# A change to a kernel

A Trainium2 kernel in Tile for eight cores. Each change is traced through the code before it is run; then its result is given, and at the end why.

## The inputs

From the reference program:

~~~python
D_MODEL = 1024
BATCH = 1
SEQ = 512
DEPTH = 1
GRID_W = 64
CTX_LEN = 256
F32 = jnp.float32
NORM_EPS = 1e-6
HG_HEADS = 4
HG_HEAD_DIM = 128
HG_WIDTH = HG_HEADS * HG_HEAD_DIM
HG_CHUNK = 32
HG_EXP_CLIP = 30.0
AT_HEADS = 8
AT_KV_HEADS = 2
AT_HEAD_DIM = 64
AT_GROUP = AT_HEADS // AT_KV_HEADS
AT_Q_BLOCK = 128
ROPE_THETA = 10000.0
HY_WIDTH = 512
HY_EMB_DIM = 33
HY_BANDS = (HY_EMB_DIM - 1) // 2
HY_FILTER_WIDTH = 64
HY_INNER = 2
HY_FAST_DECAY = 0.3
HY_SLOW_DECAY = 1.5
HY_TARGET = 1e-2
D_FF = 2816
SPLIT_SIZES = (HG_WIDTH, HG_WIDTH, HG_WIDTH, HG_WIDTH, HG_WIDTH,
               AT_HEADS * AT_HEAD_DIM, AT_KV_HEADS * AT_HEAD_DIM, AT_KV_HEADS * AT_HEAD_DIM,
               3 * HY_WIDTH, 3 * D_MODEL)
D_IN = sum(SPLIT_SIZES)
SPLIT_POINTS = tuple(sum(SPLIT_SIZES[:i + 1]) for i in range(len(SPLIT_SIZES) - 1))
kernel_name = "hybrid_dit_hgrn2_gqa_hyena_ctxprefix"
~~~

The reference program's inputs, by name, type and shape, before any split over the cores:

~~~text
x: bfloat16 [1, 512, 1024]
c: bfloat16 [1, 1024]
ctx: bfloat16 [1, 256, 1024]
c_ctx: bfloat16 [1024]
w_ada: bfloat16 [1, 1024, 6144]
b_ada: bfloat16 [1, 6144]
g_pre_mix: bfloat16 [1, 1024]
g_post_mix: bfloat16 [1, 1024]
g_pre_ffn: bfloat16 [1, 1024]
g_post_ffn: bfloat16 [1, 1024]
w_in: bfloat16 [1, 1024, 7936]
hg_lower_bounds: bfloat16 [1, 2, 512]
hg_norm: bfloat16 [1, 128]
q_norm: bfloat16 [1, 64]
k_norm: bfloat16 [1, 64]
hy_conv_w: bfloat16 [1, 3, 1536]
hy_conv_b: bfloat16 [1, 1536]
hy_w1: bfloat16 [1, 33, 64]
hy_b1: bfloat16 [1, 64]
hy_wi: bfloat16 [1, 2, 64, 64]
hy_bi: bfloat16 [1, 2, 64]
hy_freq: bfloat16 [1, 64]
hy_w_last: bfloat16 [1, 64, 1024]
hy_bias: bfloat16 [1, 512]
w_oa: bfloat16 [1, 512, 1024]
w_ob: bfloat16 [1, 512, 1024]
w_oc: bfloat16 [1, 512, 1024]
w_out: bfloat16 [1, 1024, 1024]
w_up: bfloat16 [1, 1024, 5632]
ffn_conv_w: bfloat16 [1, 3, 5632]
ffn_conv_b: bfloat16 [1, 5632]
w_down: bfloat16 [1, 2816, 1024]
~~~

## The kernel

This version passes the check below. Parts that the changes do not touch are left out, as marked.

~~~python
import math
import ml_dtypes
import numpy as np
import concourse.bass as bass
from concourse import mybir
F32 = mybir.dt.float32
BF = mybir.dt.bfloat16
U8 = mybir.dt.uint8
AF = mybir.ActivationFunctionType
OP = mybir.AluOpType
GROUPS = [list(range(8))]
EPS = 1e-6
L = 512
ds = bass.ds
def input_shard_spec():
    c8 = ("core_a", "core_b", "hbm")
    return {
        "w_oa": (None, None, c8),
        "w_ob": (None, None, c8),
        "w_oc": (None, None, c8),
        "w_down": (None, c8, None),
    }
def _tables():
# ... lines 24 to 32 left out
    sel = np.zeros((128, 2, 4, 128), np.float32)
# ... lines 34 to 43 left out
    rows = L // 64
    row = np.repeat(np.arange(rows), 64).astype(np.float32)
    col = np.tile(np.arange(64), rows).astype(np.float32)
# ... lines 47 to 73 left out
    pair = (np.arange(128)[:, None] % 32 == np.arange(128)[None, :] % 32).astype(np.float32)
# ... lines 75 to 89 left out
def kernel(tc, ins, outs, dbg=None):
    nc = tc.nc
    T = {k: nc.inline_tensor(v, name="tab_" + k) for k, v in _tables().items()}
# ... lines 93 to 96 left out
    sp, act, pool, dve, pe = nc.sync, nc.scalar, nc.gpsimd, nc.vector, nc.tensor
# ... lines 98 to 101 left out
    ):
        def S(name, shape, dt=BF):
            return sb.tile(list(shape), dt, name=name)
        def temps(tag, bufs):
            return lambda name, shape, dt=BF: wk.tile(list(shape), dt, name=name, tag=tag, bufs=bufs)
        VH, VT, VY = temps("th", 4), temps("ta", 5), temps("ty", 4)
        def banks(tag, bufs):
            return lambda shape, dt=F32: psp.tile(list(shape), dt, name=tag, tag=tag, bufs=bufs)
        PA, PS, PC = banks("pa", 2), banks("ps", 2), banks("pc", 2)
        PB = lambda shape, dt=F32: PS([128, 1024], F32)
        def gather(dst, src_, stream, whole=None):
            with tc.collective(
                replica_groups=GROUPS, shared_outs=[dst if whole is None else whole], sems=1, stream=stream
            ) as cc:
                n = cc.remote_dma_broadcast_einops(dst, src_, remote_sem=cc.sems[0], repeat="R p f -> S p R f")
                cc.wait_inc(cc.sems[0], n, acquire=[dst if whole is None else whole])
        def dump(name, ap):
            if dbg is not None:
                dbg(nc, name, ap)
        ident = S("ident", [128, 128])
        VA = S("VA", [16, 128])
        VB = S("VB", [10, 128])
        VB2 = S("VB2", [28, 128])
        vh = S("vh", [128, 28], F32)
        VC = S("VC", [4, 64])
        VC2 = S("VC2", [17, 64])
        VD = S("VD", [8, 384])
        x = S("x", [128, 6, 1024])
        ada1 = S("ada1", [128, 8, 256])
# ... lines 131 to 143 left out
        cf = S("cf", [128, 12 + 128], F32)
# ... lines 145 to 161 left out
        def load(out_, in_, lag=2):
            d = sp.dma_start(out=out_, in_=in_)
            if len(big) >= lag:
                tc.add_manual_dep(
                    d.ins,
                    big[-lag].ins.name,
                    mybir.DependencyInfo(mybir.DependencyClass.Sync, mybir.DependencyReason.DATA),
                    reason="few loads in flight",
                )
            big.append(d)
        xo = wo2[0:96, 0, :]
        g0 = act.preload_act_table_set("natural_log_exp_and_others")
        sp.dma_start(out=xo[0:64], in_=ins["x"][0, ds(pid * 64, 64), :])
# ... lines 175 to 182 left out
        sp.dma_start(out=VA[0:8, :], in_=ins["c"][0].rearrange("(k p) -> k p", p=128))
        sp.dma_start(out=VA[8:16, :], in_=ins["c_ctx"].rearrange("(k p) -> k p", p=128))
        sp.dma_start(out=ada1[:], in_=w_ada[:, :, ds(pid * 256, 256)])
        sp.dma_start(out=VB[0:8, :], in_=ins["g_pre_mix"][0].rearrange("(k p) -> k p", p=128))
        sp.dma_start(out=VB[8:10, :], in_=ins["b_ada"][0, ds(pid * 256, 256)].rearrange("(j c) -> j c", c=128))
        def win(out_, col, n):
            load(out_, w_in[:, :, ds(col, n)])
# ... lines 190 to 196 left out
        sp.dma_start(out=VC2[13:14, :], in_=ins["q_norm"][0:1, :])
        sp.dma_start(out=VC2[14:15, :], in_=ins["k_norm"][0:1, :])
        sp.dma_start(out=VC2[15:17, :], in_=ins["hg_norm"][0].rearrange("(h c) -> h c", h=2))
# ... lines 200 to 206 left out
        sp.dma_start(out=VC2[12:13, :], in_=ins["hy_bias"][0:1, ds(pid * 64, 64)])
        sp.dma_start(out=mask[:], in_=T["mask"][:, :, :])
        sp.dma_start(out=cf[:], in_=T["cf"][:, :])
# ... lines 210 to 213 left out
        sp.dma_start(out=decay[:], in_=T["decay"][:, :, ds(pid * 64, 64)])
# ... lines 215 to 217 left out
        sp.dma_start(out=tht[:], in_=T["th"][ds(pid, 1), :, :].rearrange("a p c -> (a p) c"))
        sp.dma_start(out=ropeq[:], in_=T["rope"][:, :, ds(th * 256, 256)])
        sp.dma_start(out=ropek[:], in_=T["rope"][0:64, :, :])
        sp.dma_start(out=cb[:, 0:512], in_=T["cb"][:, 128:640])
# ... lines 222 to 230 left out
        sp.dma_start(out=VB2[4:12, :], in_=ins["g_post_mix"][0].rearrange("(k p) -> k p", p=128))
        sp.dma_start(out=VB2[12:20, :], in_=ins["g_pre_ffn"][0].rearrange("(k p) -> k p", p=128))
        sp.dma_start(out=VB2[20:28, :], in_=ins["g_post_ffn"][0].rearrange("(k p) -> k p", p=128))
# ... lines 234 to 259 left out
        sel = cb[:, 512:1536].rearrange("p (j g b) -> p j g b", j=2, g=4)
        gate = [None]
        inphase = []
        def order(inst, after):
            tc.add_manual_dep(
                inst.ins,
                after.ins.name,
                mybir.DependencyInfo(mybir.DependencyClass.NoSync, mybir.DependencyReason.DATA),
                reason="table",
            )
        def phase(setname):
            g = act.preload_act_table_set(setname)
            for i_ in inphase:
                order(g, i_)
            inphase.clear()
            inphase.append(g)
            gate[0] = g
        def ACT(*a, **k):
            r = act.activation(*a, **k)
            if gate[0] is not None:
                order(r, gate[0])
            inphase.append(r)
            return r
        def sigmoids(f, k, z):
            n_ = z.shape[-1]
            t_ = wk.tile([128, 2, 256], F32, name="tnh", tag="ty", bufs=4)
            tv_ = t_[:] if len(z.shape) == 3 else t_[:, 0, :]
            ACT(tv_, z, AF.Tanh, scale=0.5)
            dve.tensor_scalar(f, tv_, 0.5, 0.5, OP.mult, OP.add)
            act.activation(k, tv_, AF.Identity, bias=half[:], scale=-0.5)
        def rstd_from(out_ap, in_ap, n):
            ACT(out_ap, in_ap, AF.Ln, bias=epst[0 : out_ap.shape[0], :], scale=1.0 / n)
            ACT(out_ap, out_ap, AF.Exp, scale=-0.5)
# ... lines 293 to 319 left out
            def xgather(g):
                gather(xa[:, g].rearrange("p r k t -> p r (k t)"), xt[:, g].rearrange("p k t -> p (k t)"), "x%d" % g, xa[:, g])
# ... lines 322 to 350 left out
        tc.add_manual_dep(
            big[fw].ins,
            pi.ins.name,
            mybir.DependencyInfo(mybir.DependencyClass.Sync, mybir.DependencyReason.DATA),
            reason="behind the gathers",
        )
        gs1 = S("gs1", [128, 8, 2], F32)
        with tc.high_priority():
            gsi = dve.scalar_tensor_tensor(
                gs1[:], mall[:, 8:16, :], 1.0, vb[:, 0:8].unsqueeze(2).to_broadcast([128, 8, 2]), OP.add, OP.mult
            )
            hx = S("hx", [128, 8, 768])
            for k in range(8):
# ... lines 364 to 366 left out
                lastd = dve.tensor_scalar(
# ... lines 368 to 371 left out
                    OP.mult,
                    OP.add,
                )
                xc_ = hx[:, k, 512:768].rearrange("p (r t) -> p r t", r=8)
                if k % 2:
                    act.activation(xc_, xk[:, :, 64:96], AF.Identity, bias=mall[:, k, 1:2], scale=gs1[:, k, 1:2])
                else:
                    pool.tensor_scalar(xc_, xk[:, :, 64:96], gs1[:, k, 1:2], mall[:, k, 1:2], OP.mult, OP.add)
        dump("hx", hx[:])
        def proj(out_ap, lhs, rhs):
            mm = [pe.matmul(out_ap, lhs(k), rhs(k), start=k == 0, stop=k == 7) for k in range(8)]
            return mm[0], mm[-1]
# ... lines 384 to 386 left out
        allx = lambda k: hx[:, k, 0:512]
        bk = PC([128, 4], BF)
        order(pe.transpose(bk[0:64, 0:4], VC[:, :], ident[0:4, 0:4]), lastm)
        vc = S("vc", [64, 4], F32)
        order(dve.tensor_copy(vc[:], bk[0:64, 0:4]), modi)
        frs = S("frs", [64, 1], F32)
        dve.tensor_scalar(frs[:], vc[:, 3:4], 1.0 / (2 * math.pi), None, OP.mult)
        order(dve.tensor_copy(hw1[:], hw1b[:]), modi)
        order(dve.tensor_copy(hwi[:], hwib[:]), modi)
        MAGIC = 12582912.0
        hall = S("hall", [64, 8, 64])
        curs = [zT[:]]
        def fstep(j):
            cur = curs[0]
            b = PC([64, 64])
            pe.matmul(b[:], hw1[:] if j == 0 else hwi[:, j - 1, :], cur, start=True, stop=True)
            y = wk.tile([64, 64], F32, name="fy", tag="fy", bufs=2)
            yi = dve.tensor_scalar(y[:], b[:], vc[:, j : j + 1], frs[:], OP.add, OP.mult)
            if j > 0:
                order(yi, (gsi, mid)[j - 1])
            kf = wk.tile([64, 64], F32, name="fk", tag="fk", bufs=1)
            dve.tensor_scalar(kf[:], y[:], MAGIC, MAGIC, OP.add, OP.subtract)
            dve.tensor_tensor(y[:], y[:], kf[:], OP.subtract)
            h_ = S("fh%d" % j, [64, 64], F32 if j < 2 else BF)
            ACT(h_[:], y[:], AF.Sin, scale=2 * math.pi * (1 - 1e-6))
            curs[0] = h_[:]
            if j == 2:
                gather(hall[:], curs[0], "filt")
        for j in range(3):
            fstep(j)
# ... lines 417 to 419 left out
        def alt(tile_ap, m, lo, hi, slot_stride=256):
            base = tile_ap[:, 0, lo:hi]
            return bass.AP(
                base.tensor, base.offset, [list(base.ap[0]), [2 * m, (hi - lo) // (2 * m)], [slot_stride + m, 2], [1, m]]
            )
        b = PA([128, 2, 256])
        bctx = PC([128, 2, 256])
        prev = None
        for g in range(2):
            for bb_, rhs_ in ((b, own), (bctx, ctxr)):
                fst, lst = proj(bb_[:, g, :], lambda k: w5[:, k, 1 + g, :], rhs_)
                if prev is not None:
                    order(fst, prev)
                prev = lst
        sigmoids(Tf[:], Kt[:], b[:])
# ... lines 435 to 438 left out
        fst, lastq = proj(bq[:], lambda k: w5[:, k, 0, :], own)
        order(fst, prev)
        q0 = S("q0", [128, 256])
        dve.tensor_copy(q0[:], bq[:])
        dve.tensor_tensor(Qt[:, 0, :], bq[:], Tf[:, 1, :], OP.mult)
        dve.tensor_tensor(Qt[:, 1, :], bq[:], Tf[:, 0, :], OP.mult)
        K0 = S("K0", [128, 256])
        dve.tensor_tensor(K0[:], Kt[:, 0, :], Kt[:, 1, :], OP.add)
        AT = S("AT", [128, 6, 256])
        atdiag = bass.AP(AT[:].tensor, AT[:].offset, [list(AT[:].ap[0]), [384, 2], [1, 128]])
        b = PA([128, 2, 128])
        for c in range(2):
            pe.matmul(b[:, c, :], K0[:, c * 128 : c * 128 + 128], q0[:, c * 128 : c * 128 + 128], start=True, stop=True)
        dve.tensor_copy(atdiag, b[:])
        Tms = [Tf]
        lvq = [None]
        def level(l):
# ... lines 456 to 458 left out
            if l < 7:
                b = PA([128, 2, 128])
                for c in range(2):
                    for e in range(2):
                        pe.matmul(
                            b[:, c, :].rearrange("p (a e m) -> p a e m", e=2, m=m)[:, :, e, :],
                            Kt[:, 1 - e, c * 128 : c * 128 + 128],
                            Qt[:, e, c * 128 : c * 128 + 128].rearrange("p (a e m) -> p a e m", e=2, m=m)[:, :, e, :],
                            start=True,
                            stop=True,
                        )
            else:
                b = PA([128, 2, 128])
                pe.matmul(b[:, 0, :], Kt[:, 0, 0:128], Qt[:, 1, 128:256], start=True, stop=True)
                pe.matmul(b[:, 1, :], Kt[:, 1, 128:256], Qt[:, 0, 0:128], start=True, stop=True)
            kv = alt(Kt[:], m, 0, 256)
            qv = alt(Qt[:], m, 0, 256)
# ... lines 476 to 480 left out
            if l < 7:
                pool.tensor_tensor(kv, kv, kt_in, OP.mult)
                dve.copy_predicated(
                    atdiag, mask[:, l, :].unsqueeze(1).to_broadcast([128, 2, 128]), b[:]
                )
                Tn = S("T%d" % (l + 1), [128, 2, nb // 2], F32)
                tv = Tm[:].rearrange("p s (a e) -> p s a e", e=2)
                dve.tensor_tensor(Tn[:], tv[:, :, :, 0], tv[:, :, :, 1], OP.mult)
                Tms[0] = Tn
            else:
                act.copy(AT[:, 0, 128:256], b[:, 0, :])
                act.copy(AT[:, 1, 0:128], b[:, 1, :])
        level(0)
        b = PC([128, 256])
        fst, lasto = proj(b[:], lambda k: w5[:, k, ds(2 - th, 1), :].rearrange("p a c -> p (a c)"), oth)
        order(fst, lastq)
        fo = VH("fo", [128, 256], F32)
        ko = VH("ko", [128, 256], F32)
        sigmoids(fo[:], ko[:], b[:])
        load(wo2[:], w_o[:, 6:8, :])
        for q in range(3):
            load(x[:, 2 * q : 2 * q + 2, :], w_o[:, 2 * q : 2 * q + 2, :])
        sp.dma_start(
            out=VD[0:6, 0:352],
            in_=ins["ffn_conv_w"][0].rearrange("t (a c) -> (t a) c", a=2)[:, ds(pid * 352, 352)],
        )
        sp.dma_start(
            out=VD[6:8, 0:352],
            in_=ins["ffn_conv_b"][0].rearrange("(a c) -> a c", a=2)[:, ds(pid * 352, 352)],
# ... lines 510 to 514 left out
        load(cb[:, 512:1536], T["cb"][:, 640:1664])
        for i, n in enumerate((128, 128, 96)):
            load(wdn[0:n, i, :], ins["w_down"][0, i * 128 : i * 128 + n, :])
        t1 = PS([128, 2, 512])
        t2 = PS([128, 2, 512])
        bqa, bkx = t1[:, 0, 0:256], t1[:, 1, :]
        bkc = t2[0:64, 0, 0:256]
        bk = PC([128, 20], BF)
        bt = PC([128, 5])
        for hf_ in range(2):
            hp = slice(hf_ * 64, hf_ * 64 + 64)
            pe.transpose(bk[hp, 0:15], VC2[0:15, :], ident[0:15, 0:15])
            pe.matmul(bt[hp, 0:4], VC2[:, :], ident[0:17, 1 + hf_ : 11 + hf_ : 3], start=True, stop=True)
            pe.matmul(bt[hp, 4:5], VC2[:, :], ident[0:17, 15 + hf_ : 16 + hf_], start=True, stop=True)
        v2 = S("v2", [128, 15], F32)
        wx0 = S("wx0", [128, 5], F32)
        act.copy(v2[:], bk[:, 0:15])
        act.copy(wx0[:], bt[:])
        hyd, qn, kn = (v2[:, i : i + 1] for i in (12, 13, 14))
        kn8 = S("kn8", [128, 1], F32)
        act.mul(kn8[:], kn, 0.125)
        fst, _ = proj(bkx, lambda k: wkx[:, k, :], allx)
        order(fst, lasto)
        level(1)
        proj(bqa, lambda k: w5[:, k, 4, :], own)
        proj(bkc, lambda k: wkx[:, k, 0:64], ctxr)
        level(2)
        bz = PC([128, 256])
        proj(bz[:], lambda k: w5[:, k, 3, :], own)
        zs = S("zs", [128, 256], F32)
# ... lines 545 to 549 left out
        act.mul(kz[:, 0:512], bkx[0:64, :], kn8[0:64, :])
        z0 = S("z0", [128, 514])
        h2_ = slice(64, 128)
        dve.memset(z0[h2_, 0:514:513], 0.0)
        dve.tensor_copy(z0[h2_, 1:513], bkx[h2_, :])
        sqq = VT("sqq", [128, 256])
        sqk = VT("sqk", [64, 768])
        act.activation(sqq[:], bqa, AF.Square)
        act.activation(sqk[:, 0:512], bkx[0:64, :], AF.Square)
        act.mul(kz[:, 512:768], bkc, kn8[0:64, :])
        act.activation(sqk[:, 512:768], bkc, AF.Square)
        qzr = VT("qzr", [128, 2, 256])
        for s in range(2):
# ... lines 563 to 568 left out
        def vt(i2):
            b = PC([128, 2, 192])
            for i in range(2):
                t0 = (i2 * 2 + i) * 128
                for k in range(8):
                    pe.matmul(b[:, i, :], hx[:, k, t0 : t0 + 128], wv[:, k, :], start=k == 0, stop=k == 7)
            act.copy(vall[:, 2 * i2 : 2 * i2 + 2, :], b[:])
        vt(0)
        level(4)
        bsq = t2[:, 1, 0:256]
        pe.matmul(bsq, bones[:], sqq[:], start=True, stop=True)
        t3 = PS([128, 1024])
        pe.matmul(t3[:, 0:512], ones[0:64, :], sqk[:, 0:512], start=True, stop=True)
        pe.matmul(t3[:, 512:768], ones[0:64, :], sqk[:, 512:768], start=True, stop=True)
        rq = VT("rq", [128, 256], F32)
        rk = S("rk", [128, 768], F32)
        rstd_from(rq[:], bsq, 64)
        rstd_from(rk[:], t3[:, 0:768], 64)
        vt(1)
        level(5)
# ... lines 589 to 595 left out
        for s in range(2):
            pe.matmul(t5[:, 0:512], perm[0:64, 2 + s, :], kzr[:, s, :], start=s == 0, stop=s == 1)
        pe.matmul(t5[:, 512:768], perm[0:64, 2, :], kz[:, 512:768], start=True, stop=True)
        dve.tensor_tensor(krT[:], t5[:, 0:768], rk[:], OP.mult)
        b = PC([128, 4, 128])
        for i in range(4):
            pe.matmul(b[:, i, :], hall[:, 2 * i : 2 * i + 2, :].rearrange("a r t -> a (r t)"), wl[:].rearrange("a g c -> a (g c)"), start=True, stop=True)
        hf = VY("hf", [128, 4, 2, 64], F32)
        for g in range(2):
            dve.tensor_tensor(hf[:, :, g, :], b[:, :, g * 64 : g * 64 + 64], decay[:], OP.mult)
        hsd = S("hsd", [128, 4, 2, 64])
        dve.tensor_tensor(hsd[:, :, 0, :], hf[:, :, 0, :], hf[:, :, 1, :], OP.add)
        dve.tensor_tensor(hsd[:, :, 1, :], hf[:, :, 0, :], hf[:, :, 1, :], OP.subtract)
        kr_ = S("kfr", [128, 4, 64], F32)
# ... lines 610 to 612 left out
        level(6)
        zb = zero1[:].to_broadcast([128, 256])
        def scan_suffix(slot, f):
            order(dve.tensor_tensor_scan(PSc[:, slot, 0:256][:, ::-1], f[:, ::-1], zb, 1.0, OP.mult, OP.add), lvq[0])
        def scan_prefix(slot, f):
            dve.tensor_tensor_scan(PSc[:, slot, 1:257], f, zb, 1.0, OP.mult, OP.add)
        scan_suffix(0, fc[:, 0, :])
        scan_prefix(1, fc[:, 1, :])
# ... lines 621 to 623 left out
        Ko = S("Ko", [128, 2, 256])
        pool.tensor_tensor(Kc[:, 0, :], kc[:, 0, :], PSc[:, 0, 1:257], OP.mult)
        pool.tensor_tensor(Kc[:, 1, :], kc[:, 1, :], PSc[:, 1, 0:256], OP.mult)
        pool.tensor_tensor(Ko[:, 0, :], ko[:], PSc[:, 2, 1:257], OP.mult)
        pool.tensor_tensor(Ko[:, 1, :], ko[:], PSc[:, 3, 0:256], OP.mult)
        cq = S("cq", [128, 2], F32)
        dve.scalar_tensor_tensor(
            cq[:], tht[:, ::-1], PSc[:, 2, 0:1], tht[:], OP.mult, OP.add
        )
        def kd(ft):
            b = PC([128, 2, 128])
            for cs in range(2):
                for i in range(4):
# ... lines 637 to 643 left out
            t1 = wk.tile([128, 2, 64], F32, name="kt", tag="kt", bufs=2)
            act.activation(t1[:, 0, :], b[:, 1, 0:64], AF.Copy, scale=cf[:, 4 + ft : 5 + ft])
            act.activation(t1[:, 1, :], b[:, 1, 64:128], AF.Copy, scale=cf[:, 8 + ft : 9 + ft])
            dve.scalar_tensor_tensor(
                kr_[:, ft, :], b[:, 0, 0:64], cf[:, ft : ft + 1], t1[:, 0, :], OP.mult, OP.add
            )
            dve.scalar_tensor_tensor(
                ki_[:, 0, ft, :], b[:, 0, 64:128], cf[:, 4 + ft : 5 + ft], t1[:, 1, :], OP.mult, OP.add
            )
        level(7)
        mneg = S("mneg", [128, 4], F32)
        psm = S("psm", [128, 4], F32)
        PT = S("PT", [128, 4, 6, 128])
# ... lines 657 to 660 left out
        def score2(i):
            for j in range(2):
                stiles[2 * i + j] = PS([128, 1024])
            for sl in (slice(0, 512), slice(512, 768)):
                for j in range(2):
                    hp = slice(64 * j, 64 * j + 64)
                    mm = pe.matmul(
                        stiles[2 * i + j][:, sl],
                        qrT[hp, i * 128 : i * 128 + 128],
                        krT[hp, sl],
                        start=True,
                        stop=True,
                    )
        def soft(t):
            st = stiles[t]
            dve.reduce_max(mneg[:, t : t + 1], st[:, 0:768], axis=mybir.AxisListType.X, negate=True)
            ACT(pbf[t][:], st[:, 0:768], AF.Exp, bias=mneg[:, t : t + 1], accum_out=psm[:, t : t + 1])
            dve.reciprocal(psm[:, t : t + 1], psm[:, t : t + 1])
        def ptr(t):
            i, j = t // 2, t % 2
            b = PA([128, 6, 128], BF)
            for c in range(6):
                lastptr[0] = pe.transpose(b[:, c, :], pbf[t][:, c * 128 : c * 128 + 128], ident[:])
            if t % 2:
                act.copy(PT[:, t], b[:])
            else:
                dve.tensor_copy(PT[:, t], b[:])
        pvs = {}
        lastpv = [None]
        def pv(t):
            b = PA([128, 64])
            for c in range(6):
                lastpv[0] = pe.matmul(b[:], PT[:, t, c, :], vall[:, c, 128:192], start=c == 0, stop=c == 5)
            ob = wk.tile([128, 64], BF, name="ob", tag="ob", bufs=4)
            dve.tensor_scalar(ob[:], b[:], psm[:, t : t + 1], None, OP.mult)
            pvs[t] = ob
        gz = S("gz", [128, 3, 512])
        gt = gz
        behind = [None]
        gps = [None]
        def gate_z(g):
            if g == 0:
                b = PC([128, 512])[:]
            else:
                if g == 1:
                    gps[0] = PS([128, 2, 512])
                b = gps[0][:, g - 1, :]
            fst, _ = proj(b, lambda k: wg[:, k, g, :], allx)
            if behind[0] is not None:
                order(fst, behind[0])
            ACT(gz[:, g, :], b, AF.Tanh, scale=0.5)
        dgx = S("dgx", [128, 3, 128])
        dg0 = S("dg0", [128, 3, 64])
        for t_ in range(3):
            dve.tensor_scalar(dgx[:, t_, :], ident[:], wx0[:, t_ : t_ + 1], None, OP.mult)
            dve.tensor_scalar(dg0[h2_, t_, :], ident[h2_, 64:128], v2[h2_, 3 * t_ : 3 * t_ + 1], None, OP.mult)
        zx = S("zx", [128, 514])
        dve.memset(zx[:, 0:514:513], 0.0)
        score2(0)
        bxv = PC([128, 512])
        proj(bxv[:], lambda k: wxv[:, k, :], allx)
        act.copy(zx[:, 1:513], bxv[:])
        Qc = S("Qc", [128, 2, 256])
        for s in range(2):
            dve.tensor_scalar(Qc[:, s, :], Qt[:, s, :], cq[:, s : s + 1], None, OP.mult)
        b = PA([128, 2, 256])
        for c in range(2):
            pe.matmul(
                b[:, c, :],
                Ko[:, ds(1 - th, 1), c * 128 : c * 128 + 128].rearrange("p a c -> p (a c)"),
                Qt[:, ds(th, 1), :].rearrange("p a c -> p (a c)"),
                start=True,
                stop=True,
            )
        act.copy(AT[:, 2:4, :], b[:])
        b = PA([128, 2, 256])
        for c in range(2):
            pe.matmul(b[:, c, :], Kc[:, 0, c * 128 : c * 128 + 128], Qc[:, 1, :], start=True, stop=False)
            pe.matmul(b[:, c, :], Kc[:, 1, c * 128 : c * 128 + 128], Qc[:, 0, :], start=False, stop=True)
        dve.tensor_copy(AT[:, 4:6, :], b[:])
        dump("AT", AT[:])
        soft(0)
        b = PC([128, 512])
        for t_ in range(3):
            pe.matmul(b[:], dgx[:, t_, :], zx[:, t_ : t_ + 512], start=t_ == 0, stop=t_ == 2)
        cvx = VY("cvx", [64, 512], F32)
        act.activation(cvx[:], b[0:64, :], AF.Identity, bias=wx0[0:64, 3:4])
        u = S("u", [64, 512])
        dve.scalar_tensor_tensor(u[:], b[64:128, :], wx0[64:128, 3:4], cvx[:], OP.add, OP.mult)
        soft(1)
        kd(0)
        bo = PA([128, 256])
        for n_, c in enumerate((0, 1, 2, 3, 4, 5)):
            if c < 2:
                lhs = vtok[:, ds(th * 2 + c, 1), :].rearrange("p a c -> p (a c)")
            elif c < 4:
                lhs = vtok[:, ds(2 - th * 2 + (c - 2), 1), :].rearrange("p a c -> p (a c)")
            else:
                lhs = vtok[:, c, :]
            pe.matmul(bo[:], lhs, AT[:, c, :], start=n_ == 0, stop=n_ == 5)
        sqo = VH("sqo", [128, 256])
        act.activation(sqo[:], bo[:], AF.Square)
        b = PA([128, 256])
        pe.matmul(b[:], ones[:], sqo[:], start=True, stop=True)
        rso = VH("rso", [128, 256], F32)
        rstd_from(rso[:], b[:], 128)
        og = VH("og", [128, 256], F32)
        dve.scalar_tensor_tensor(og[:], bo[:], wx0[:, 4:5], zs[:], OP.mult, OP.mult)
# ... lines 769 to 771 left out
        c_all = S("c_all", [128, 8, 256])
        a_all = ada1
        b_all = S("b_all", [128, 8, 256])
        gather(a_all[:], am[:], "a")
        phase("exp_and_others")
        ptr(0)
        pv(0)
        b = PC([128, 4, 64], BF)
        for i in range(4):
            pe.transpose(b[:, i, :], u[:, i * 128 : i * 128 + 128], ident[0:64, 0:64])
        uT = S("uT", [128, 4, 64])
        act.copy(uT[:], b[:])
        kd(1)
        gate_z(0)
# ... lines 786 to 792 left out
        dve.tensor_scalar(ki_[:, 1], ki_[:, 0], -1.0, None, OP.mult)
        b = PC([64, 512])
        for t_ in range(3):
            pe.matmul(b[:], dg0[h2_, t_, :], z0[h2_, t_ : t_ + 512], start=t_ == 0, stop=t_ == 2)
        cv0 = S("cv0", [64, 512], F32)
        act.activation(cv0[:], b[:], AF.Identity, bias=v2[0:64, 9:10])
        bU = PC([128, 2, 4, 64])
        for ft in range(4):
            for cs in range(2):
# ... lines 802 to 810 left out
        y2 = VY("y2", [128, 2, 4, 64], F32)
        dve.tensor_tensor(y1[:], bU[:], kr_[:].unsqueeze(1).to_broadcast([128, 2, 4, 64]), OP.mult)
        dve.tensor_tensor(y2[:, 0], bU[:, 1], ki_[:, 0], OP.mult)
        dve.tensor_tensor(y2[:, 1], bU[:, 0], ki_[:, 1], OP.mult)
        Y = S("Y", [128, 2, 4, 64])
        dve.tensor_tensor(Y[:], y1[:], y2[:], OP.add)
        ptr(2)
        pv(2)
        ptr(3)
        behind[0] = lastptr[0]
        gate_z(1)
        pv(3)
        b = PA([128, 256], BF)
        for t in range(4):
            j, i = t % 2, t // 2
            pe.transpose(b[64 * j : 64 * j + 64, i * 128 : i * 128 + 128], pvs[t][:], ident[:])
        bmi = act.copy(bm[:], b[:])
        inphase.append(bmi)
        dump("bm", bm[:])
        gather(b_all[:], bm[:], "b")
        by = PC([64, 512])
        for cs in range(2):
            for ft in range(4):
                lastby = pe.matmul(by[:], Y[:, cs, ft, :], dft[:, ft, cs, :], start=cs == 0 and ft == 0, stop=cs == 1 and ft == 3)
        ct = VY("ct", [128, 256], F32)
        cm = S("cm", [128, 256])
        for h in range(2):
            hp, ht = slice(64 * h, 64 * h + 64), slice(256 * h, 256 * h + 256)
            dve.scalar_tensor_tensor(ct[hp, :], u[:, ht], hyd[0:64, :], by[:, ht], OP.mult, OP.add)
            dve.tensor_tensor(cm[hp, :], ct[hp, :], cv0[:, ht], OP.mult)
        dump("cm", cm[:])
        gather(c_all[:], cm[:], "c")
        behind[0] = lastby
        gate_z(2)
        bk = PC([128, 28], BF)
        pe.transpose(bk[:], VB2[:], ident[0:28, 0:28])
        dve.tensor_copy(vh[:], bk[:])
        b = PC([128, 4])
        for j in range(4):
            for k in range(8):
                pe.matmul(
                    b[:, j : j + 1], ada2[:, k, j * 128 : j * 128 + 128], src[:, k, 0:1], start=k == 0, stop=k == 7
                )
        mod2 = S("mod2", [128, 4], F32)
        dve.tensor_tensor(mod2[:], b[:], vh[:, 0:4], OP.add)
        mall2 = S("mall2", [128, 32], F32)
        gather(mall2[:].rearrange("p (r j) -> p r j", r=8), mod2[:], "ada2", mall2[:])
        b = PC([128, 24], BF)
        for i, n_ in enumerate((128, 128, 96)):
            pe.transpose(b[0:n_, i * 8 : i * 8 + 8], VD[:, i * 128 : i * 128 + n_], ident[0:8, 0:8])
        vd = S("vd", [128, 24], F32)
        dve.tensor_copy(vd[:, 0:16], b[:, 0:16])
        dve.tensor_copy(vd[0:96, 16:24], b[0:96, 16:24])
        vdr = vd[:].rearrange("p (i r a) -> p i r a", i=3, r=4)
        b = PC([128, 8, 64], BF)
        for k in range(8):
            pe.transpose(b[:, k, :], xc[:, k * 128 : k * 128 + 128], ident[0:64, 0:64])
        xT = S("xT", [128, 8, 64])
        act.copy(xT[:], b[:])
        gm8 = S("gm8", [128, 8], F32)
        gs8 = S("gs8", [128, 8], F32)
        g5 = S("g5", [128, 8], F32)
        dve.scalar_tensor_tensor(gm8[:], mall2[:, 0:8], 0.5, vh[:, 4:12], OP.mult, OP.mult)
        dve.scalar_tensor_tensor(gs8[:], mall2[:, 16:24], 1.0, vh[:, 12:20], OP.add, OP.mult)
        dve.tensor_tensor(g5[:], mall2[:, 24:32], vh[:, 20:28], OP.mult)
        sh8 = mall2[:, 8:16]
        wvf = wv[:].rearrange("p k c -> p (k c)").rearrange("p (z k t) -> p z k t", z=3, k=8)
        GS, SH, x1 = wvf[:, 0], wvf[:, 1], wvf[:, 2]
        pool.tensor_copy(GS, gs8[:].unsqueeze(2).to_broadcast([128, 8, 64]))
        pool.tensor_copy(SH, sh8.unsqueeze(2).to_broadcast([128, 8, 64]))
        b = PC([128, 256])
        for j in range(2):
            dg = wk.tile([128, 4, 32], BF, name="dg", tag="dg", bufs=2)
            g5j = g5[:].rearrange("p (g j) -> p g j", j=2)[:, :, j]
            dve.tensor_copy(dg[:], g5j.unsqueeze(2).to_broadcast([128, 4, 32]))
            pe.matmul(
                b[:, j * 128 : j * 128 + 128], dg[:].rearrange("p g t -> p (g t)"), ident[:], start=True, stop=True
            )
        G5 = S("G5", [128, 256], F32)
        act.copy(G5[:], b[:])
        phase("natural_log_exp_and_others")
        ba = PA([128, 512])
        for k in range(4):
            pe.matmul(ba[:], woa[:, k, :], a_all[:, 2 * k : 2 * k + 2, :].rearrange("p a t -> p (a t)"), start=k == 0, stop=k == 3)
        bb = PA([128, 512])
        for k in range(4):
            pe.matmul(bb[:], wob[:, k, :], b_all[:, 2 * k : 2 * k + 2, :].rearrange("p a t -> p (a t)"), start=k == 0, stop=k == 3)
        bct = PS([128, 2, 512])
        bc = [bct[:, h, 0:256] for h in range(2)]
        for k in range(8):
            for h in range(2):
                hp = slice(64 * h, 64 * h + 64)
                lastc = pe.matmul(bc[h], woc[hp, k, :], c_all[hp, k, :], start=k == 0, stop=k == 7)
        def keep_warm(n, after):
            b = PC([128, 512])
            for _ in range(n):
                mm = pe.matmul(b[:], ident[:], hx[:, 0, 0:512], start=True, stop=True)
                order(mm, after)
                after = mm
            return after
        kw = keep_warm(8, lastc)
        m1 = VY("m1", [128, 512])
        m2 = VY("m2", [128, 512])
        m3 = VY("m3", [128, 512])
        mT = S("mT", [128, 512])
        dve.scalar_tensor_tensor(m1[:], gt[:, 0, :], 1.0, ba[:], OP.add, OP.mult)
        dve.scalar_tensor_tensor(m2[:], gt[:, 1, :], 1.0, bb[:], OP.add, OP.mult)
        dve.tensor_tensor(m1[:], m1[:], m2[:], OP.add)
        for h in range(2):
            ht = slice(256 * h, 256 * h + 256)
            dve.scalar_tensor_tensor(m3[:, ht], gt[:, 2, ht], 1.0, bc[h], OP.add, OP.mult)
        dve.tensor_tensor(
            mT[:].rearrange("p (s h t) -> p h s t", s=8, h=2),
            m1[:].rearrange("p (h s t) -> p h s t", s=8, h=2),
            m3[:].rearrange("p (h s t) -> p h s t", s=8, h=2),
            OP.add,
        )
        dump("mT", mT[:])
        ma = S("ma", [128, 8, 64])
        with tc.collective(replica_groups=GROUPS, shared_outs=[ma[:]], sems=1, stream="m") as cc:
            n = cc.remote_dma_broadcast_einops(
                ma[:], mT[:].rearrange("p (s t) -> p s t", s=8), remote_sem=cc.sems[0], rearrange="R p S t -> S p R t"
            )
            cc.wait_inc(cc.sems[0], n, acquire=[ma[:]])
        by2 = PA([128, 8, 64])
        for blk in range(8):
# ... lines 937 to 940 left out
        def over_ch(ap):
            return ap.unsqueeze(2).to_broadcast([128, 8, 64])
        def over_blk(ap):
            return ap.unsqueeze(1).to_broadcast([128, 8, 64])
        def tok_rstd(name, src_ap, sc):
            sq = VH(name + "q", [128, 8, 64])
            act.activation(sq[:], src_ap, AF.Square)
            b = PC([128, 64])
            for blk in range(8):
                lastn = pe.matmul(b[:], ones[:], sq[:, blk, :], start=blk == 0, stop=blk == 7)
            r = S(name, [128, 64], F32)
            rb = S(name + "b", [128, 64])
            ACT(r[:], b[:], AF.Ln, bias=epst[:], scale=sc / 1024)
            ACT(rb[:], r[:], AF.Exp, scale=-0.5)
            return rb, lastn
        r1, lastn = tok_rstd("r1", by2[:], 0.25)
        keep_warm(4, lastn)
        yg = VY("yg", [128, 8, 64])
        dve.tensor_tensor(yg[:], by2[:], over_ch(gm8[:]), OP.mult)
        x1m = VY("x1m", [128, 8, 64])
        dve.tensor_tensor(x1m[:], yg[:], over_blk(r1[:]), OP.mult)
        dve.tensor_tensor(x1, x1m[:], xT[:], OP.add)
        dump("x1", x1)
        r2, lastn = tok_rstd("r2", x1, 1.0)
        phase("silu_and_others")
        xg = VY("xg", [128, 8, 64])
        dve.tensor_tensor(xg[:], x1, GS, OP.mult)
        xn = VY("xn", [128, 8, 64])
        h2 = S("h2", [128, 2, 8, 32])
        h2a = dft[:].rearrange("p i s f -> p (i s f)").rearrange("p (h r f) -> p h r f", h=2, r=8)
        h2f = dft[:].rearrange("p i s f -> p (i s f)").rearrange("p (s k t) -> p s k t", s=16, k=8)
        with tc.collective(replica_groups=GROUPS, shared_outs=[h2a], sems=2, stream="h") as cc:
            nh = []
            for h in range(2):
                ht = slice(32 * h, 32 * h + 32)
                dve.tensor_tensor(
                    xn[:, :, ht], xg[:, :, ht], r2[:, ht].unsqueeze(1).to_broadcast([128, 8, 32]), OP.mult
                )
                dve.tensor_tensor(h2[:, h], xn[:, :, ht], SH[:, :, ht], OP.add)
                nh.append(
                    cc.remote_dma_broadcast_einops(
                        h2a[:, h], h2[:, h].rearrange("p k t -> p (k t)"), remote_sem=cc.sems[h], repeat="R p f -> S p R f"
                    )
                )
            for h in range(2):
                cc.wait_inc(cc.sems[h], nh[h], acquire=[h2a[:, h]])
        b = PC([128, 2, 256], BF)
        for h in range(2):
            for k in range(8):
                lastx = pe.transpose(
                    b[(k // 2) * 32 : (k // 2) * 32 + 32, h, (k % 2) * 128 : (k % 2) * 128 + 128],
                    x1[:, k, 32 * h : 32 * h + 32],
                    ident[:],
                )
        xr = S("xr", [128, 2, 256])
        act.copy(xr[:], b[:])
        keep_warm(6, lastx)
        sT = PT[:].rearrange("p z c t -> p (z c t)")[:, 0:1536].rearrange("p (i h t) -> p i h t", i=3, h=2)
        NI = (128, 128, 96)
        edge = [None, None]
        def up(h, i):
            n_ = NI[i]
            cvs = []
            for a in range(2):
                b = (PC if a else PA)([128, 288])
                w = lambda k: wup[:, k, a, i * 128 : i * 128 + n_]
                if h == 0:
                    for k in range(8):
                        mm = pe.matmul(b[0:n_, 0:256], w(k), h2f[:, 0:8, k, :], start=k == 0, stop=k == 7)
                        if k == 0 and i > 0:
                            order(mm, edge[1 - a])
                    for k in range(8):
                        edge[a] = pe.matmul(b[0:n_, 256:257], w(k), h2f[:, 8, k, 0:1], start=k == 0, stop=k == 7)
                    o, lo, hi = 0, slice(1, 256), slice(0, 256)
                else:
                    for k in range(8):
                        pe.matmul(b[0:n_, 0:288], w(k), h2f[:, 7:16, k, :], start=k == 0, stop=k == 7)
                    o, lo, hi = 32, slice(0, 256), slice(0, 255)
                tap = lambda j: vdr[0:n_, i, j, a : a + 1]
                cv = VY("cv", [128, 256], F32)
                act.activation(cv[0:n_, :], b[0:n_, o : o + 256], AF.Identity, bias=tap(3), scale=tap(1))
                for sl, sh_, j in ((lo, -1, 0), (hi, 1, 2)):
                    dve.scalar_tensor_tensor(
                        cv[0:n_, sl], b[0:n_, o + sl.start + sh_ : o + sl.stop + sh_], tap(j), cv[0:n_, sl], OP.mult, OP.add
                    )
                cvs.append(cv)
            sa = VT("sa", [128, 256], F32)
            ACT(sa[0:n_, :], cvs[0][0:n_, :], AF.Silu)
            dve.tensor_tensor(
                sT[0:n_, i, h, :].rearrange("p (j s q) -> p s j q", s=8, j=2),
                sa[0:n_, :].rearrange("p (s j q) -> p s j q", s=8, j=2),
                cvs[1][0:n_, :].rearrange("p (s j q) -> p s j q", s=8, j=2),
                OP.mult,
            )
        fs = w5[:].rearrange("p k j c -> p (k j c)")[:, 0:4096].rearrange("p (i c) -> p i c", i=4)
        fr = hx[:].rearrange("p k t -> p (k t)")[:, 0:4096].rearrange("p (i c) -> p i c", i=4)
        evac = [None]
        def down(h):
            with tc.collective(replica_groups=GROUPS, shared_outs=[fr[:, 2 * h : 2 * h + 2, :]], sems=2, stream="f%d" % h) as cc:
                nf = []
                for j in range(2):
                    bd = PS([128, 2, 512])
                    i4 = 2 * h + j
                    for k, n_ in enumerate(NI):
                        for c in range(2):
                            pe.matmul(
                                bd[:, c, :],
                                sT[0:n_, k, h, j * 128 : j * 128 + 128],
                                wdn[0:n_, k, c * 512 : c * 512 + 512],
                                start=k == 0,
                                stop=k == 2,
                            )
                    act.copy(fs[:, i4, 0:512], bd[:, 0, :])
                    evac[0] = dve.tensor_copy(fs[:, i4, 512:1024], bd[:, 1, :])
                    nf.append(
                        cc.remote_dma_broadcast_einops(
                            fr[:, i4, :], fs[:, i4, :], remote_sem=cc.sems[j], rearrange="R (S q) f -> S (R q) f"
                        )
                    )
                for j in range(2):
                    cc.wait_inc(cc.sems[j], nf[j], acquire=[fr[:, 2 * h + j, :]])
        every = ada2[:].rearrange("p k c -> p (k c)").rearrange("p (h r c) -> p h r c", h=2, r=8)
        fin = S("fin", [128, 2, 256])
        zsink = S("zsink", [128, 2])
        ssf = S("ssf", [128, 2], F32)
        rf = S("rf", [128, 2], F32)
        def final(h):
            bf_ = PA([128, 256])
            for j in range(2):
                for g in range(4):
                    pe.matmul(
                        bf_[:],
                        sel[:, j, g, :],
                        fr[:, 2 * h + j, g * 256 : g * 256 + 256],
                        start=j == 0 and g == 0,
                        stop=j == 1 and g == 3,
                    )
            sqf = VH("sqf", [128, 256])
            act.activation(sqf[:], bf_[:], AF.Square, accum_out=ssf[:, h : h + 1])
            b = PC([128, 1])
            pe.matmul(b[:], cf[:, 12:140], ssf[:, h : h + 1], start=True, stop=True)
            rstd_from(rf[:, h : h + 1], b[:], 1024)
            fo_ = VH("fo_", [128, 256], F32)
            dve.tensor_tensor(fo_[:], bf_[:], G5[:], OP.mult)
            order(
                dve.scalar_tensor_tensor(fin[:, h, :], fo_[:], rf[:, h : h + 1], xr[:, h, :], OP.mult, OP.add), evac[0]
            )
            if h == 0:
                pz = pool.tensor_copy(zsink[:], fs[:, 3, 1022:1024])
                with tc.issue_after(pz.ins):
                    gather(every[:, h], fin[:, h, :], "z%d" % h)
            else:
                gather(every[:, h], fin[:, h, :], "z%d" % h)
            ov = out[0].rearrange("(h r t) c -> h t r c", h=2, r=8)
            for g in range(4):
                (sp if g % 2 or h == 0 else act).dma_start(
                    out=ov[h, :, :, g * 256 : g * 256 + 256], in_=every[32 * g : 32 * g + 32, h]
                )
        for i in range(3):
            up(0, i)
        up(1, 0)
        down(0)
        up(1, 1)
        up(1, 2)
        phase("natural_log_exp_and_others")
        down(1)
        final(0)
        final(1)
~~~

## The check

Each version is built for the chip and then run in the instruction-level simulator with its race detector on. The run must end, and the outputs must be finite and agree with the reference within bounds. A version can fail by a data race, a semaphore race, a deadlock, NaN or inf, wrong values, a read of memory that it has not written, or a refusal by the build. The simulator fills memory that was never written with NaN and refuses most reads of bytes that still belong to an earlier tile. Tile gives a tile its slot at its first write; tiles of one tag take their slots in the order in which the code first writes them, while other ready work may be reordered; a deadlock over slots is found when the kernel is built.

## Change 1, to the kernel above

~~~diff
--- before.py
+++ after.py
@@ -878,7 +878,7 @@
         GS, SH, x1 = wvf[:, 0], wvf[:, 1], wvf[:, 2]
         pool.tensor_copy(GS, gs8[:].unsqueeze(2).to_broadcast([128, 8, 64]))
         pool.tensor_copy(SH, sh8.unsqueeze(2).to_broadcast([128, 8, 64]))
-        b = PC([128, 256])
+        b, bh = PC([128, 256]), PC([128, 256])
         for j in range(2):
             dg = wk.tile([128, 4, 32], BF, name="dg", tag="dg", bufs=2)
             g5j = g5[:].rearrange("p (g j) -> p g j", j=2)[:, :, j]
@@ -886,8 +886,18 @@
             pe.matmul(
                 b[:, j * 128 : j * 128 + 128], dg[:].rearrange("p g t -> p (g t)"), ident[:], start=True, stop=True
             )
+            pe.matmul(bh[0:64, j * 128 : j * 128 + 128], dg[:, :, 0:16], ident[:], start=True, stop=True)
         G5 = S("G5", [128, 256], F32)
         act.copy(G5[:], b[:])
+        G5j = S("G5j", [64, 256], F32)
+        act.copy(G5j[:], bh[0:64, :])
+        pair = S("pair", [64, 64], F32)
+        pool.tensor_tensor(
+            pair[:].rearrange("p (g q) -> p g q", q=16),
+            cf[0:64, 12:28].unsqueeze(1).to_broadcast([64, 4, 16]),
+            cf[0:64, 28:44].unsqueeze(1).to_broadcast([64, 4, 16]),
+            OP.add,
+        )
         phase("natural_log_exp_and_others")
         ba = PA([128, 512])
         for k in range(4):
@@ -994,6 +1004,13 @@
                 )
         xr = S("xr", [128, 2, 256])
         act.copy(xr[:], b[:])
+        idj = ident[:].rearrange("p (g j q) -> p j g q", j=2, q=16)
+        xrj = [None, None]
+        b = PC([64, 2, 256])
+        for j in range(2):
+            lastx = pe.matmul(b[:, j, :], idj[:, j], xr[:, 1, :], start=True, stop=True)
+            xrj[j] = S("xr1%d" % j, [64, 256])
+            act.copy(xrj[j][:], b[:, j, :])
         keep_warm(6, lastx)
         sT = PT[:].rearrange("p z c t -> p (z c t)")[:, 0:1536].rearrange("p (i h t) -> p i h t", i=3, h=2)
         NI = (128, 128, 96)
@@ -1060,42 +1077,42 @@
                 for j in range(2):
                     cc.wait_inc(cc.sems[j], nf[j], acquire=[fr[:, 2 * h + j, :]])
         every = ada2[:].rearrange("p k c -> p (k c)").rearrange("p (h r c) -> p h r c", h=2, r=8)
-        fin = S("fin", [128, 2, 256])
         zsink = S("zsink", [128, 2])
-        ssf = S("ssf", [128, 2], F32)
-        rf = S("rf", [128, 2], F32)
-        def final(h):
+        ssf = S("ssf", [128, 3], F32)
+        rf = S("rf", [128, 3], F32)
+        def final(rows, i, sels, G, pair, res, dst, stream, after=None, behind=False):
             bf_ = PA([128, 256])
-            for j in range(2):
+            n = 4 * len(sels)
+            for m, (tile_, sl) in enumerate(sels):
                 for g in range(4):
-                    pe.matmul(
-                        bf_[:],
-                        sel[:, j, g, :],
-                        fr[:, 2 * h + j, g * 256 : g * 256 + 256],
-                        start=j == 0 and g == 0,
-                        stop=j == 1 and g == 3,
+                    lastm[0] = pe.matmul(
+                        bf_[0:rows, :],
+                        sl[:, g],
+                        fr[:, tile_, g * 256 : g * 256 + 256],
+                        start=m == 0 and g == 0,
+                        stop=m == len(sels) - 1 and g == 3,
                     )
             sqf = VH("sqf", [128, 256])
-            act.activation(sqf[:], bf_[:], AF.Square, accum_out=ssf[:, h : h + 1])
+            act.activation(sqf[0:rows, :], bf_[0:rows, :], AF.Square, accum_out=ssf[0:rows, i : i + 1])
             b = PC([128, 1])
-            pe.matmul(b[:], cf[:, 12:140], ssf[:, h : h + 1], start=True, stop=True)
-            rstd_from(rf[:, h : h + 1], b[:], 1024)
+            pe.matmul(b[0:rows, :], pair, ssf[0:rows, i : i + 1], start=True, stop=True)
+            r = rf[0:rows, i : i + 1]
+            rstd_from(r, b[0:rows, :], 1024)
             fo_ = VH("fo_", [128, 256], F32)
-            dve.tensor_tensor(fo_[:], bf_[:], G5[:], OP.mult)
-            order(
-                dve.scalar_tensor_tensor(fin[:, h, :], fo_[:], rf[:, h : h + 1], xr[:, h, :], OP.mult, OP.add), evac[0]
-            )
-            if h == 0:
+            dve.tensor_tensor(fo_[0:rows, :], bf_[0:rows, :], G, OP.mult)
+            f = S("fin%d" % i, [rows, 256])
+            last = dve.scalar_tensor_tensor(f[:], fo_[0:rows, :], r, res, OP.mult, OP.add)
+            if after is not None:
+                order(last, after)
+            if behind:
                 pz = pool.tensor_copy(zsink[:], fs[:, 3, 1022:1024])
                 with tc.issue_after(pz.ins):
-                    gather(every[:, h], fin[:, h, :], "z%d" % h)
+                    gather(dst, f[:], stream)
             else:
-                gather(every[:, h], fin[:, h, :], "z%d" % h)
-            ov = out[0].rearrange("(h r t) c -> h t r c", h=2, r=8)
-            for g in range(4):
-                (sp if g % 2 or h == 0 else act).dma_start(
-                    out=ov[h, :, :, g * 256 : g * 256 + 256], in_=every[32 * g : 32 * g + 32, h]
-                )
+                gather(dst, f[:], stream)
+        lastm = [None]
+        evj = [every[0:64, 1], ada1[:].rearrange("p k c -> p (k c)")[0:64, 0:2048].rearrange("p (r c) -> p r c", r=8)]
+        sj = sel[:].rearrange("p j g (k a q) -> p j g a k q", a=2, q=16)
         for i in range(3):
             up(0, i)
         up(1, 0)
@@ -1104,5 +1121,15 @@
         up(1, 2)
         phase("natural_log_exp_and_others")
         down(1)
-        final(0)
-        final(1)
+        final(128, 0, [(0, sel[:, 0]), (1, sel[:, 1])], G5[:], cf[:, 12:140], xr[:, 0, :], every[:, 0], "z0", evac[0], True)
+        ov = out[0].rearrange("(h r t) c -> h t r c", h=2, r=8)
+        for g in range(4):
+            sp.dma_start(out=ov[0, :, :, g * 256 : g * 256 + 256], in_=every[32 * g : 32 * g + 32, 0])
+        keep_warm(8, lastm[0])
+        for j in range(2):
+            ej = evj[j]
+            final(64, 1 + j, [(2 + j, sj[:, 0, :, 0])], G5j[:], pair[:], xrj[j][:], ej, "z1%d" % j)
+            for g in range(4):
+                (sp if g % 2 else act).dma_start(
+                    out=ov[1, 16 * j : 16 * j + 16, :, g * 256 : g * 256 + 256], in_=ej[16 * g : 16 * g + 16]
+                )
~~~

### Trace

1. Hunks, in diff order.
 - G5 block: a second `pc` tile `bh`, two matmuls with `dg[:, :, 0:16]`, new tiles `G5j` [64,256] F32 and `pair` [64,64] F32, and a Pool add over `cf`.
 - After `xr`: a new `pc` tile [64,2,256], two matmuls with strided `ident`, tiles `xr10` and `xr11`. `lastx` is rebound.
 - `final`: generalized to `rows`. `fin` becomes `fin0..fin2`, `ssf` and `rf` have three columns, `lastm` is rebound, and `evj` aliases `every[0:64, 1]` and `ada1`. `sj` is a view of `sel`.
 - Calls: one 128-row final, 8 warm matmuls, then two 64-row finals on streams `z10` and `z11`, with output DMAs of 16 rows.

2. `bh` values. `dg[p,g,t] = g5[p, 2g+j]` for every t. With `dg[:, :, 0:16]` as stationary operand the output has 4*16 = 64 rows, and row 16g+q, column 128j+c holds `g5[c, 2g+j]`. That is `G5` row 32g+t with 16 rows per group. The j=0 and j=1 matmuls fill columns 0-127 and 128-255 of rows 0-63, all that `G5j` copies.

3. Do two live `pc` tiles stall? `PC` has 2 slots. First writes are b, then bh. They need only `dg`, `ident` and the release of earlier tiles such as the `xT` source, whose reader is `act.copy`. Both are drained by `act.copy`, which waits on nothing newer. `dg` has two buffers and each is read by both matmuls of its trip. `start=True` on the second half clears written-bits over the bank, but, as the Trainium skill's PSUM page states, not the data, and nothing accumulates there afterwards. Banks total pa 2 + ps 2*2 + pc 2 = 8, unchanged.

4. `pair` values. `cf` is [128, 140], and columns 12:140 are the operand by which the passing `final` sums rows across groups; the table's definition is `arange % 32 ==`. Columns 12:28 are 1 where p%32 = q, and columns 28:44 where p%32 = 16+q. Their sum is 1 exactly where p%16 = q, repeated over four groups. Row 16g+q of `ssf` therefore adds the four rows with equal q. The packing of `cf` is in `_tables`, partly left out, so the reading rests on the slice `cf[:, 12:140]`. Pool reads and writes only SBUF here, and `cf` was loaded by one full DMA. Legal and initialized.

5. `xrj` values. Transposes put `x1[c, k, 32h+t]` at row 32(k//2)+t, column 128(k%2)+c. `idj[:, j]` selects ident columns 32g+16j+q as output row 16g+q. For j=0, g=1, q=3: source row 35 goes to row 19. For j=1, g=3, q=15: source row 127 goes to row 63. The tile [64,2,256] F32 is 2048 bytes, one bank. Multiplication by identity returns the bf16 values exactly, so the residual is unchanged.

6. Ordering around it. Transposes, `act.copy` into `xr`, matmuls, copies, then `keep_warm(6, lastx)`. The warm matmuls take a `pc` slot third, after the transpose tile is read. The edge from `lastx` points forward only. No cycle.

7. Selection in the 64-row finals. In `down`, tile 2h+j holds tokens ordered (s q) with j fixed, and after the exchange the partitions of `fr` are (R q). The old result layout was row 32g+16j+q, as the old output DMA and `xr` require. `sel`'s fill is left out, but summing over R and landing at 32g+16j+q is what the passing addition of both j needs. `sj[:, 0, :, 0]` fixes j=0, a=0 and leaves [p, g, k, q], and `sl[:, g]` is [128,4,16] over columns 32k+q. Row 16R+q maps to 16g+q. Is it wrong for tile 3 to use sel's j=0? Its partitions carry the same (R q) order, and only the destination offset differed by 16, which the compact layout drops. The selection is right for both tiles.

8. Legality of the strided stationary operand. Steps are 32 and 1, partitions come from dim 0 and there are 64 columns. The Trainium skill's SBUF page describes an operand as one start address with step/count pairs and allows later dims along the partition. Output rows are 0:64, starting at partition 0. Whether the builder accepts a three-dimensional `lhsT` without flattening is not shown by a printed line of the old kernel; this remains a risk, not a finding.

9. Arithmetic per row. `bf_[0:64]`, `ssf[0:64, i]`, `b[0:64]`, `rf[0:64, i]`, `G5j`, `xrj[j]` and the result `f` all have 64 rows from partition 0. Column i is 0, 1, 2 within three columns. `rstd_from` slices `epst[0:64]`. Only one tensor input of each DVE instruction is in PSUM. `evac[0]` is evaluated at the call, after `down(1)`, so it is not None.

10. `lastm` rebinding. The earlier printed use, `order(pe.transpose(...VC...), lastm)`, is executed long before `lastm = [None]`. `final` sets `lastm[0]` before `keep_warm(8, lastm[0])` reads it. Closed.

11. Does `keep_warm` read bytes in flight? `fr` aliases `hx` flat 0:4096, so `hx[:, 0, 0:512]` is `fr[:, 0, 0:512]`. `down(0)` wrote it remotely, and `cc.wait_inc(..., acquire=[fr[:, 2 * h + j, :]])` declares the arrival as a write to that tile. The warm matmuls read after it, as do the `final` matmuls. `down(1)` writes only tiles 2 and 3, flat 2048:4096. The bytes are finite and have no concurrent writer. Its `pc` slot comes after the pair-sum tile of the first final.

12. Remote destinations. `every[0:64, 1]` lies in `ada2`, whose reads end with the `mod2` matmuls. The second destination is all 2048 columns of `ada1` on 64 partitions, also `a_all`. Could a peer write `z11` while this core still reads `a_all` for `ba`? The gather names it: `shared_outs=[dst if whole is None else whole]`, so the collective's readiness covers the local `ba` reads and the old `a` arrival. Further, `z11` carries data computed from `fr[:, 3]`, which needs every core's second `down(1)` send. That send depends through sT, h2, x1 and `ma` on each core's `ba`. Thus every core has finished reading `a_all`. A like chain covers `ada2`: x1 also depends through `gm8` and `mall2` on every core's `mod2`.

13. Semaphores and queue order. Each gather has its own stream name and one semaphore, with its wait count taken from its own broadcast. `z10` depends on f1's j=0 arrivals and `z11` on the j=1 arrivals. Neither send is needed by any `down(1)` send, and `z10` is computed from `fr[:, 2]` behind the `cc.wait_inc` that is traced after both `down(1)` sends, so a Pool queue cannot hold `z10` ahead of a j=0 send that peers need for it. `pz` and its `issue_after` still surround only `z0`.

14. Output DMAs. `ov[1, 16j:16j+16, :, 256g:256g+256]` is [16,8,256] and `ej[16g:16g+16]` is [16,8,256]. Last trip j=1, g=3: tokens t=16..31, channels 768..1023, source rows 48..63. Together with the four h=0 DMAs the output is written once everywhere. Each reads after its acquire.

15. Tag pressure. `pa` gives `bf_` three times over two slots; the third waits for `fo_` of the first, which needs only its own norm. `th` has four slots for six tiles, with finished readers. SBUF grows by `G5j` 1024, `pair` 256, `xr1*` 1024 and `fin` 512, about 2.8 KiB per partition. The total cannot be formed because allocations are left out.

16. Weighing. No value, ordering or slot fault follows from the printed lines. The riskiest new access is the remote write into `ada1`, closed by its `shared_outs` declaration and by the data chain through `ba`. What remains is build refusal by space or by the unflattened `lhsT`, neither supported by a line. The forecast is that the version passes.

Verdict before the run: it passes the check (chance of passing: 80 in 100).

### Result

The version was refused by the build.

~~~text
AssertionError: matmul: the stationary operand (lhsT) lowers to [[128, 128], [32, 4], [1, 16]], which must be a [K, M] pattern with exactly one free dimension (got 3 dims including the partition dim); slice or rearrange lhsT so its free dims merge (the compiler back end: "RHS AP can only have one free dimension")
~~~

## Trying a fix

Step 8 left this as a risk. `[[128, 128], [32, 4], [1, 16]]` is `dg[:, :, 0:16]`: row 128, 128 partitions, four groups stepping 32, 16 elements each. `idj[:, j]` has the same pattern, and `sj[:, 0, :, 0]` the same unmergeable pair; all three need one free dimension.

~~~diff
--- before.py
+++ after.py
@@ -887,5 +887,7 @@
                 b[:, j * 128 : j * 128 + 128], dg[:].rearrange("p g t -> p (g t)"), ident[:], start=True, stop=True
             )
-            pe.matmul(bh[0:64, j * 128 : j * 128 + 128], dg[:, :, 0:16], ident[:], start=True, stop=True)
+            pe.matmul(
+                bh[0:64, j * 128 : j * 128 + 128], dg[:].rearrange("p g t -> p (g t)")[:, 0:128:2], ident[:], start=True, stop=True
+            )
         G5 = S("G5", [128, 256], F32)
         act.copy(G5[:], b[:])
@@ -1005,9 +1007,12 @@
         xr = S("xr", [128, 2, 256])
         act.copy(xr[:], b[:])
-        idj = ident[:].rearrange("p (g j q) -> p j g q", j=2, q=16)
+        idj = VY("idj", [128, 2, 4, 16])
+        dve.tensor_copy(idj[:], ident[:].rearrange("p (g j q) -> p j g q", j=2, q=16))
         xrj = [None, None]
         b = PC([64, 2, 256])
         for j in range(2):
-            lastx = pe.matmul(b[:, j, :], idj[:, j], xr[:, 1, :], start=True, stop=True)
+            lastx = pe.matmul(
+                b[:, j, :], idj[:, j].rearrange("p g q -> p (g q)"), xr[:, 1, :], start=True, stop=True
+            )
             xrj[j] = S("xr1%d" % j, [64, 256])
             act.copy(xrj[j][:], b[:, j, :])
@@ -1113,5 +1118,4 @@
         lastm = [None]
         evj = [every[0:64, 1], ada1[:].rearrange("p k c -> p (k c)")[0:64, 0:2048].rearrange("p (r c) -> p r c", r=8)]
-        sj = sel[:].rearrange("p j g (k a q) -> p j g a k q", a=2, q=16)
         for i in range(3):
             up(0, i)
@@ -1127,7 +1131,12 @@
             sp.dma_start(out=ov[0, :, :, g * 256 : g * 256 + 256], in_=every[32 * g : 32 * g + 32, 0])
         keep_warm(8, lastm[0])
+        sj = VY("sj", [128, 4, 64])
+        dve.tensor_copy(
+            sj[:].rearrange("p g (k q) -> p (g k) q", q=16),
+            cb[:, 512:1024].rearrange("p (k a q) -> p k a q", a=2, q=16)[:, :, 0],
+        )
         for j in range(2):
             ej = evj[j]
-            final(64, 1 + j, [(2 + j, sj[:, 0, :, 0])], G5j[:], pair[:], xrj[j][:], ej, "z1%d" % j)
+            final(64, 1 + j, [(2 + j, sj[:])], G5j[:], pair[:], xrj[j][:], ej, "z1%d" % j)
             for g in range(4):
                 (sp if g % 2 else act).dma_start(
~~~

`dg` is constant inside a group, so column 2m lies in group m//16 and one step of 2 gives the 64 columns wanted. The two copies pack the other operands into contiguous blocks of 64, with the same columns as before. They take `ty` slots, whose earlier tiles have finished readers, so SBUF does not grow by them. Risks left: the SBUF total of the change itself, and a fault in the split last gathers that the refusal hid. A pass is likelier than not. Chance of passing: 72 in 100.

The patched version passed the check.

The run confirms that three stationary operands with one free dimension each satisfy the build, and that memory and the split gathers pass; the patched version was not run on a chip. The patch cures the fault and keeps the change. It gives up in-place views: two DVE copies now take `ty` slots, so each waits for an earlier tile's readers. No run tested one hunk alone. Step 8 spoke only of the last operand, `sl[:, g]`; the first two are added by the try.

## Why change 1 failed

The rule comes from the message: without `perf_mode=DoubleRow`, as in this kernel, a matmul's `lhsT` must lower to one partition dimension and exactly one free dimension, so a sliced operand is legal only where its free dimensions merge. The message names no call; the `dg` matmul is the first in the code that fits it. Before the change every printed multi-dimensional stationary slice was flattened by a `rearrange` whose dimensions do merge, such as those of `hall`, `Ko` and `vtok`.

On a chip. The build refuses this version, so no program exists and nothing reaches a chip.

The trace in hindsight. Step 8 went wrong. It derived the steps correctly, "Steps are 32 and 1", but closed the place as "a risk, not a finding". It leaned on the general statement that an operand holds several step/count pairs, which describes addressing and does not by itself make that form legal for a stationary operand.

The printed code gave the hint. The call directly above the new matmul flattens the same tile with `dg[:].rearrange("p g t -> p (g t)")`, while moving operands such as `h2f[:, 0:8, k, :]` stay multi-dimensional. Step 8 was also attached only to `sl[:, g]`. Steps 2 and 5 checked values for `dg[:, :, 0:16]` and `idj[:, j]` without asking about their form.

Step 16 then said that an unflattened `lhsT` was not "supported by a line". The contrast above supported it. Step 15's sum of about 2.8 KiB recounts correctly: 1024 + 256 + 1024 + 512 = 2816 bytes. The patched version keeps these tiles and passes, so space was not a second fault. Step 15's remark that `fo_` needs its own norm is false, though harmless: `fo_` is the product of `bf_` and `G` alone.

To carry over. When a change slices or permutes a matmul's stationary operand, write out its lowered step/count pairs and check that all free dimensions merge into one. A multi-dimensional moving operand in the passing code does not license the same shape for `lhsT`.
